# A change to a kernel

A Trainium2 kernel in Tile. Each change is traced through the code before it is run; then its result is given, and at the end why.

## The inputs

From the reference program:

~~~python
D_MODEL = 1024
BATCH = 1
SEQ = 512
DEPTH = 1
CHUNK = 64
HEAD_DIM = 64
N_HEADS_A = 8
N_HEADS_B = 8
WIDTH_A = N_HEADS_A * HEAD_DIM
WIDTH_B = N_HEADS_B * HEAD_DIM
LEFT_CHUNKS = 8
BAND = (LEFT_CHUNKS + 1) * CHUNK
MAX_REL = 128
N_REL = 2 * MAX_REL + 1
SB_BLOCK = 128
N_EXPERTS = 16
N_GROUPS = 4
EXPERTS_PER_GROUP = N_EXPERTS // N_GROUPS
TOP_K = 2
D_EXPERT = 512
ALPHA = (2 * DEPTH) ** 0.25
BETA_INIT = (8 * DEPTH) ** -0.25
LN_EPS = 1e-5
SPLIT_A = 3 * WIDTH_A
SPLIT_B = SPLIT_A + 3 * WIDTH_B
PROJ_COLS = SPLIT_B + 2 * D_MODEL
kernel_name = "hybrid_chunked_relpos_stickbreaking_grouped_moe_deepnorm"
_drawn_inputs = setup_inputs
def setup_inputs(seed: int = 0) -> dict:
    key = jax.random.key(seed)
    ks = jax.random.split(key, 16)
    f32 = jnp.float32
    col_scale = np.ones((PROJ_COLS,), np.float32)
    col_scale[2 * WIDTH_A:3 * WIDTH_A] = BETA_INIT
    col_scale[SPLIT_A + 2 * WIDTH_B:SPLIT_B] = BETA_INIT
    x = jax.random.normal(ks[0], (BATCH, SEQ, D_MODEL), f32)
    w_in = jax.random.normal(ks[1], (DEPTH, D_MODEL, PROJ_COLS), f32) * D_MODEL ** -0.5 * jnp.asarray(col_scale)
    rel_bias = jax.random.normal(ks[2], (DEPTH, N_HEADS_A, N_REL), f32) * 0.1
    w_up_a = jax.random.normal(ks[3], (DEPTH, WIDTH_A, D_MODEL), f32) * WIDTH_A ** -0.5 * BETA_INIT
    w_up_b = jax.random.normal(ks[4], (DEPTH, WIDTH_B, D_MODEL), f32) * WIDTH_B ** -0.5 * BETA_INIT
    w_out = jax.random.normal(ks[5], (DEPTH, D_MODEL, D_MODEL), f32) * D_MODEL ** -0.5 * BETA_INIT
    ln1_g = 1.0 + 0.02 * jax.random.normal(ks[6], (DEPTH, D_MODEL), f32)
    ln1_b = 0.02 * jax.random.normal(ks[7], (DEPTH, D_MODEL), f32)
    w_router = jax.random.normal(ks[8], (D_MODEL, N_EXPERTS), f32) * D_MODEL ** -0.5
    b_router = 0.01 * jax.random.normal(ks[9], (N_EXPERTS,), f32)
    w_gate = jax.random.normal(ks[10], (DEPTH, N_EXPERTS, D_MODEL, D_EXPERT), f32) * D_MODEL ** -0.5 * BETA_INIT
    w_up = jax.random.normal(ks[11], (DEPTH, N_EXPERTS, D_MODEL, D_EXPERT), f32) * D_MODEL ** -0.5 * BETA_INIT
    w_down = jax.random.normal(ks[12], (DEPTH, N_EXPERTS, D_EXPERT, D_MODEL), f32) * D_EXPERT ** -0.5 * BETA_INIT
    ln2_g = 1.0 + 0.02 * jax.random.normal(ks[13], (DEPTH, D_MODEL), f32)
    ln2_b = 0.02 * jax.random.normal(ks[14], (DEPTH, D_MODEL), f32)
    return {"x": x, "w_in": w_in, "rel_bias": rel_bias, "w_up_a": w_up_a, "w_up_b": w_up_b,
            "w_out": w_out, "ln1_g": ln1_g, "ln1_b": ln1_b, "w_router": w_router,
            "b_router": b_router, "w_gate": w_gate, "w_up": w_up, "w_down": w_down,
            "ln2_g": ln2_g, "ln2_b": ln2_b}
def setup_inputs(seed=0):
    import zlib
    import numpy as np
    out = dict(_drawn_inputs(seed))
    spreads = {}
    factors = {'rel_bias': 8.0, 'w_up_a': 4.006, 'b_router': 16.346, 'ln2_g': 7.529, 'ln2_b': 7.885}
    for name, (base, spread) in spreads.items():
        noise = np.random.default_rng([zlib.crc32(name.encode()), seed]).standard_normal(out[name].shape)
        drawn = base * np.exp(spread * noise) if base else spread * noise
        out[name] = __import__('jax').numpy.asarray(drawn.astype(out[name].dtype))
    for name, factor in factors.items():
        out[name] = (out[name] * factor).astype(out[name].dtype)
    return out
~~~

## The kernel

This version passes the check below. Parts that the changes do not touch are left out, as marked.

~~~python
from contextlib import ExitStack
import concourse.bass as bass
import concourse.tile as tile
from concourse import mybir
from concourse._compat import with_exitstack
F32 = mybir.dt.float32
F32R = mybir.dt.float32r
BF = mybir.dt.bfloat16
I32 = mybir.dt.int32
AF = mybir.ActivationFunctionType
OP = mybir.AluOpType
AX = mybir.AxisListType
P = 128
S = 512
D = 1024
KT = D // P
NT = S // P
HD = 64
NE = 16
DE = 512
CAP = 128
ALPHA = 2.0 ** 0.25
EPS = 1e-5
SCALE = HD ** -0.5
NEG = -1.0e30
BIG = 16384
TINY = 2.0 ** -126
NG = 8
NRAW = 23
NRAW3 = 11
AHEAD = 4
GATHERS = ((2, 1),), ((2, 1),), (), ((1, 0), (2, 1))
RAW1 = 2
EARLY = 2
RING = 4
NXG = 2
LASTP = 180
WARM = 8
WARM2 = 8
WARM3 = 4
WARM4 = 2
NWO1 = 2
@with_exitstack
def kernel_body(ctx: ExitStack, tc: tile.TileContext, xT, x, wq, wv, relr, wupa, wupb, wout,
                      ln1g, ln1b, wrt, brt, gbc, wg, wu, wd, ln2g, ln2b, out):
    nc = tc.nc
    PSUM = bass.MemoryType.PSUM
    def sb(name, bufs=1, side="left"):
        return tc.tile_pool(name=name, bufs=bufs, side=side, reuse_waits="tile")
    def ps(name):
        return tc.tile_pool(name=name, bufs=1, space=PSUM, reuse_waits="tile")
    const = ctx.enter_context(sb("const"))
    ring = ctx.enter_context(sb("ring"))
    dram = ctx.enter_context(tc.tile_pool(name="dram", bufs=1, space=bass.MemoryType.DRAM))
    ctx.enter_context(nc.allow_non_contiguous_dma(reason="row layouts"))
    x1d = dram.tile([S, D], F32, name="x1d")
    x1k = dram.tile([S, D], F32, name="x1k")
    jp = const.tile([P, P], I32, name="jp")
    nc.gpsimd.iota(jp, pattern=[[1, P]], base=0, channel_multiplier=-1)
    ident = const.tile([P, P], F32, name="ident")
    nc.vector.tensor_scalar(ident, jp, 0.0, None, op0=OP.is_equal)
    identb = const.tile([P, P], BF, name="identb")
    nc.vector.tensor_scalar(identb, jp, 0.0, None, op0=OP.is_equal)
    sbmask = const.tile([P, P], BF, name="sbmask")
    nc.vector.tensor_scalar(sbmask, jp, 0.0, NEG, op0=OP.is_ge, op1=OP.mult)
    tri = const.tile([P, P], BF, name="tri")
    nc.vector.tensor_scalar(tri, jp, 0.0, None, op0=OP.is_gt)
    mhalf = const.tile([P, 1], F32, name="mhalf")
    nc.gpsimd.memset(mhalf, -0.5)
    ones = const.tile([P, P], BF, name="ones")
    nc.gpsimd.memset(ones, 1.0)
    onesf = const.tile([P, P], F32, name="onesf")
    nc.gpsimd.memset(onesf, 1.0)
    slots = const.tile([P, P], F32, name="slots")
    nc.gpsimd.iota(slots, pattern=[[1, P]], base=1, channel_multiplier=0,
                   allow_small_or_imprecise_dtypes=True)
    off4 = const.tile([P, NT], F32, name="off4")
    nc.gpsimd.iota(off4, pattern=[[-P, NT]], base=1, channel_multiplier=0,
                   allow_small_or_imprecise_dtypes=True)
    c4 = const.tile([P, 4], F32, name="c4")
    nc.gpsimd.iota(c4, pattern=[[-1, 4]], base=4, channel_multiplier=0, allow_small_or_imprecise_dtypes=True)
    tie = const.tile([P, 4, 4], F32, name="tie")
    nc.gpsimd.iota(tie, pattern=[[-1, 4], [1, 4]], base=0, channel_multiplier=0, allow_small_or_imprecise_dtypes=True)
    nc.vector.tensor_scalar(tie, tie, 0.0, -TINY, op0=OP.is_lt, op1=OP.mult)
    tokf = const.tile([P, NT, NE], F32, name="tokf")
    nc.gpsimd.iota(tokf, pattern=[[P, NT], [0, NE]], base=BIG, channel_multiplier=1,
                   allow_small_or_imprecise_dtypes=True)
    part = const.tile([P, 1], BF, name="part")
    nc.gpsimd.iota(part, pattern=[[0, 1]], base=0, channel_multiplier=1, allow_small_or_imprecise_dtypes=True)
    aux = const.tile([P, NT], BF, name="aux")
    nc.gpsimd.iota(aux, pattern=[[P, NT]], base=-BIG, channel_multiplier=0,
                   allow_small_or_imprecise_dtypes=True)
    ordered, pe_order = [False], [False]
    def ko(ins):
        pe = pe_order[0] and ins.ins.engine == mybir.EngineType.PE
        return tc.keep_in_program_order(ins) if ordered[0] or pe else ins
    def split_hi(raw, eng="a"):
        hi = ring.tile([P, 1024], F32R, name="whi", bufs=RING)
        lo = ring.tile([P, 1024], F32R, name="wlo", bufs=RING)
        if eng == "a":
            ko(nc.scalar.activation(hi, raw, AF.Copy))
        else:
            ko(nc.vector.tensor_copy(hi, raw))
        return raw, hi, lo
    def split_lo(raw, hi, lo, eng="v"):
        e = nc.vector if eng == "v" else nc.gpsimd
        ko(e.tensor_tensor(lo, raw, hi.bitcast(F32), op=OP.subtract))
        return hi, lo
    def split(raw, eng="a", leng="v"):
        return split_lo(*split_hi(raw, eng), leng)
    def split_w(src):
        raw = raw1.tile([P, 1024], F32, name="raw", bufs=RAW1)
        nc.sync.dma_start(raw, src)
        return split(raw)
    def busy(o, n):
        for _ in range(n):
            ko(nc.tensor.matmul(o.rearrange("p (k f) -> p k f", k=4), ones, ones[:, None, :].to_broadcast([P, 4, P]),
                                start=True, stop=True))
    def mm3(o, ahi, alo, bhi, blo, start, stop):
        ko(nc.tensor.matmul(o, ahi, bhi, start=start, stop=False))
        ko(nc.tensor.matmul(o, ahi, blo, start=False, stop=False))
        ko(nc.tensor.matmul(o, alo, bhi, start=False, stop=stop))
    e_r1 = ExitStack()
    raw1 = e_r1.enter_context(sb("raw1", side="right"))
    e_o = ExitStack()
    opool = e_o.enter_context(sb("o", side="right"))
    e_x = ExitStack()
    xpool = e_x.enter_context(sb("xt", side="right"))
    e_g = ExitStack()
    gpool = e_g.enter_context(sb("gates", side="right"))
    e_at = ExitStack()
    at = e_at.enter_context(sb("at", side="right"))
    aps = e_at.enter_context(ps("aps"))
    xhi = xpool.tile([P, KT, S], F32R, name="xhi")
    xlo = xpool.tile([P, KT, S], F32R, name="xlo")
    VT = []
    OH = [opool.tile([P, 4, S], F32R, name=f"ohi{b}") for b in range(2)]
    OL = [opool.tile([P, 4, S], F32R, name=f"olo{b}") for b in range(2)]
    def load_x(c, first):
        raw = at.tile([P, 1024], F32, name="xr", bufs=2)
        if c == 0:
            w = raw1.tile([P, 1024], F32, name="raw", bufs=RAW1)
            hi = ring.tile([P, 1024], F32R, name="whi", bufs=RING)
            lo = ring.tile([P, 1024], F32R, name="wlo", bufs=RING)
            parts = [slice(0, 512), slice(512, 1024)]
        else:
            parts = [slice(0, 1024)]
        for k, cs in enumerate(parts):
            n = 2 // len(parts)
            nc.sync.dma_start(raw[:, cs].rearrange("p (k t) -> p k t", k=n),
                              xT[(2 * c + k) * P:(2 * c + k + n) * P].rearrange("(k p) t -> p k t", p=P))
            if c == 0:
                nc.scalar.dma_start(w[:, cs], first[:, cs])
        for k in range(2):
            cs = slice(k * 512, (k + 1) * 512)
            nc.scalar.activation(xhi[:, 2 * c + k], raw[:, cs], AF.Copy)
            nc.vector.tensor_tensor(xlo[:, 2 * c + k], raw[:, cs], xhi[:, 2 * c + k].bitcast(F32), op=OP.subtract)
            if c == 0:
                nc.scalar.activation(hi[:, cs], w[:, cs], AF.Copy)
                nc.vector.tensor_tensor(lo[:, cs], w[:, cs], hi[:, cs].bitcast(F32), op=OP.subtract)
        return (hi, lo) if c == 0 else None
    def values(b):
        VT.append(at.tile([P, NT, 512], F32, name=f"v{b}"))
        acc = [aps.tile([P, 512], F32, name="s" if i < 2 else "tp", bufs=2) for i in range(NT)]
        for c in range(4):
            w = load_x(c, wv[b, c]) if b == 0 else None
            hi, lo = w or split_w(wv[b, c])
            for k in range(2):
                for i in range(NT):
                    kt = 2 * c + k
                    ts = slice(i * P, (i + 1) * P)
                    mm3(acc[i], xhi[:, kt, ts], xlo[:, kt, ts], hi[:, k * 512:(k + 1) * 512],
                        lo[:, k * 512:(k + 1) * 512], kt == 0, kt == KT - 1)
        for i in range(NT):
            nc.scalar.activation(VT[b][:, i], acc[i], AF.Copy)
    def project(col, done, psum=None):
        st = {}
        def step(kt):
            if kt == 0:
                st["w"] = split_w(wq[col])
                st["o"] = psum() if psum else aps.tile([P, S], F32, name="pj", bufs=3)
            hi, lo = st["w"]
            cs = slice(kt * P, (kt + 1) * P)
            mm3(st["o"], hi[:, cs], lo[:, cs], xhi[:, kt], xlo[:, kt], kt == 0, kt == KT - 1)
            if kt == KT - 1:
                done(st["o"])
        return [lambda kt=kt: step(kt) for kt in range(KT)]
    def qk_proj(b, pr):
        heads = [[], []]
        sgn = -SCALE if b == 0 else SCALE
        def q_done(pq):
            for h in range(2):
                hs = slice(h * HD, (h + 1) * HD)
                q = at.tile([P, S], F32R, name="q", bufs=4)
                nc.scalar.activation(q[0:HD], pq[hs], AF.Copy, scale=sgn)
                nc.vector.scalar_tensor_tensor(q[HD:P], pq[hs], sgn, q[0:HD].bitcast(F32),
                                               op0=OP.mult, op1=OP.subtract)
                heads[h].append(q)
        def k_done(pk):
            for h in range(2):
                hs = slice(h * HD, (h + 1) * HD)
                k1 = at.tile([P, S], F32R, name="k1", bufs=4)
                k2 = at.tile([P, S], F32R, name="k2", bufs=4)
                for z in range(2):
                    nc.scalar.activation(k1[z * HD:(z + 1) * HD], pk[hs], AF.Copy)
                for z in range(2):
                    nc.vector.tensor_tensor(k2[z * HD:(z + 1) * HD], pk[hs], k1[0:HD].bitcast(F32),
                                            op=OP.subtract)
                heads[h] += [k1, k2]
        return project(12 * b + pr, q_done), project(12 * b + 4 + pr, k_done), heads
    def scores(hd, i, mask):
        q, k1, k2 = hd
        n = (i + 1) * P
        nn = max(n, 256)
        s = aps.tile([P, S], F32, name="s", bufs=2)
        qs = q[:, i * P:(i + 1) * P]
        ko(nc.tensor.matmul(s[:, :nn], qs, k1[:, :nn], start=True, stop=False))
        ko(nc.tensor.matmul(s[:, :nn], qs, k2[:, :nn], start=False, stop=not mask))
        if mask:
            ko(nc.tensor.matmul(s[:, n - P:n], identb, sbmask, start=False, stop=True))
        return s
    class Head:
        def __init__(self, b, pr, h, hd):
            self.b, self.h, self.head, self.hd = b, h, 2 * pr + h, hd
            self.p, self.off = [], 0
        def S(self, i):
            (self.softmax if self.b == 0 else self.sticks)(i)
        def softmax(self, i):
            if i == 0:
                self.tb = at.tile([P, S], F32, name="bt", bufs=2)
                nc.sync.dma_start(self.tb, relr[self.head])
                nc.gpsimd.tensor_scalar(self.tb, self.tb, -1.0, 1.0, op0=OP.mult, op1=OP.mult)
                nc.gpsimd.memset(self.tb[0:HD, S - HD:S], -NEG)
                self.st = at.tile([P, 3, NT], F32, name="st", bufs=2)
# ... lines 235 to 237 left out
            l = at.tile([P, S], F32, name="l", bufs=2)
            nc.vector.tensor_tensor_reduce(l[:, :n], s[:, :n], self.tb[:, S - n:], scale=1.0, scalar=-NEG,
                                           op0=OP.add, op1=OP.min, accum_out=st[:, 0, i:i + 1])
            p = at.tile([P, S], F32, name="p", bufs=6)
# ... lines 242 to 246 left out
        def sticks(self, i):
            n = (i + 1) * P
            s = scores(self.hd, i, True)
            kp = at.tile([P, S], F32, name="l", bufs=2)
            nc.scalar.activation(kp[:, :n], s[:, :n], AF.Sigmoid, scale=-1.0)
            bt = at.tile([P, S], F32, name="bt", bufs=2)
            nc.scalar.activation(bt[:, :n], s[:, :n], AF.Sigmoid)
            g = at.tile([P, S], F32, name="g", bufs=2)
            nc.vector.tensor_tensor_scan(g[:, :n][:, ::-1], kp[:, :n][:, ::-1], kp[:, :n][:, ::-1],
                                         1.0, op0=OP.mult, op1=OP.bypass)
            p = at.tile([P, S], F32, name="p", bufs=6)
# ... lines 258 to 260 left out
        def T(self, u):
            if u == 0:
                self.pT = at.tile([P, 1280], F32, name="pT", bufs=2)
            tp = aps.tile([P, S], F32, name="tp", bufs=2)
# ... lines 265 to 274 left out
        def V(self, pv):
            hs = slice(self.h * HD, (self.h + 1) * HD)
            cs = slice(self.head * HD, (self.head + 1) * HD)
            off = 0
            for j in range(NT):
                n = S - j * P
                ko(nc.tensor.matmul(pv[hs, j * P:], VT[self.b][:, j, cs], self.pT[:, off:off + n],
                                    start=j == 0, stop=j == NT - 1))
                off += n
    logits = []
    def gate(c, b, g, psum=None):
        def done(pg):
            if phase[0]:
                nc.scalar.activation(g, pg, AF.Sigmoid)
            else:
                nc.scalar.activation(g, pg, AF.Copy)
                logits.append(g)
        return project(24 + 8 * b + c, done, psum)
    early, queue, phase = {}, [], [0]
    for n in range(NG):
        c, b = divmod(n, 2)
        early[c, b] = gpool.tile([P, S], F32, name=f"ge{n}")
        queue += gate(c, b, early[c, b])
    def run(steps, n=KT):
        for f in steps[:n]:
            f()
        del steps[:n]
    pe_order[0] = True
    pairs = [(b, pr) for b in range(2) for pr in range(4)]
    busy(aps.tile([P, S], F32, name="pv", bufs=1), WARM)
# ... lines 305 to 310 left out
    def products(k):
        b, pr = pairs[k // 2]
        if k % 2 == 0:
            pvs.append(aps.tile([P, S], F32, name="pv", bufs=1))
        heads_[k].V(pvs[-1])
        if k % 2:
            nc.scalar.activation(OH[b][:, pr], pvs[-1], AF.Copy)
            nc.vector.tensor_tensor(OL[b][:, pr], pvs[-1], OH[b][:, pr].bitcast(F32), op=OP.subtract)
    pvs = []
    for k in range(2 * len(pairs)):
# ... lines 321 to 325 left out
        H = Head(b, pr, k % 2, heads[k % 2])
        if k % 2 == 0:
            nxt = None
            if k // 2 + 1 < len(pairs):
                Q, K, nxt = qk_proj(*pairs[k // 2 + 1])
                F = [Q, K]
            else:
                F = [queue, queue]
# ... lines 334 to 375 left out
    xn = [raw3.tile([P, D], F32, name=f"raw{NRAW + 8 + i}") for i in range(NT - 1)]
    xn.append(x1p.tile([P, D], F32, name="xn"))
    lnw = x1p.tile([P, 2, D], F32, name="lnw")
    nc.scalar.dma_start(lnw[:, 0], ln1g.to_broadcast([P, D]))
    nc.scalar.dma_start(lnw[:, 1], ln1b.to_broadcast([P, D]))
    wr = mp.tile([P, KT, NE], F32, name="wr")
    nc.scalar.dma_start(wr, wrt.rearrange("(k p) e -> p k e", p=P))
    gb = mp.tile([P, 2, KT], F32, name="gb")
    nc.scalar.dma_start(gb, gbc)
    br = mp.tile([1, NE], F32, name="br")
    nc.scalar.dma_start(br, brt)
    wrb = mp.tile([P, KT, NE], F32, name="wrb")
# ... lines 388 to 391 left out
    MH, ML = ([raw3.tile([P, KT, P], F32R, name=f"raw{NRAW + 2 * i + n}") for i in range(NT)] for n in range(2))
    rsum = mp.tile([P, 2, NE], F32, name="rsum")
# ... lines 394 to 396 left out
    pgb = mps.tile([P, 2, NE], F32, name="tx")
    nc.tensor.matmul(pgb, onesf, rsum, start=True, stop=True)
    gbw = mp.tile([P, 2, NE], F32, name="gbw")
    nc.vector.tensor_copy(gbw, pgb)
    wo = []
    for c2 in range(KT // 2):
        gates = {}
        for c in (2 * c2, 2 * c2 + 1):
            for b in range(2):
                if (c, b) in early:
                    g = early[c, b]
                else:
                    g = mp.tile([P, S], F32, name=f"g{b}", bufs=2)
                    run(gate(c, b, g, lambda: mps.tile([P, S], F32, name="a", bufs=3)))
                gates[c, b] = g
        for b, wup in enumerate((wupa, wupb)):
            hi, lo = split_w(wup[c2])
            for c in (2 * c2, 2 * c2 + 1):
                g = gates[c, b]
                pu = mps.tile([P, S], F32, name="a", bufs=3)
# ... lines 417 to 434 left out
    xgb = [keep.tile([P, D], F32, name=f"xg{j}") for j in range(NXG)]
    loaded, nbig = [], [0]
    nwo = 8 - NWO1
    rota = [*range(nwo, NRAW), *range(nwo)]
    rota += [NRAW + n for n in (0, 1, 2, 3, 8, 4, 5, 6, 9, 7, 10)]
    def slot(n):
        return n if n < nwo else rota[(n - nwo) % len(rota)]
    def place(n, dt=F32):
        return (rawp if n < NRAW else raw3).tile([P, 1024], dt, name=f"raw{n}")
    def big(dt=F32):
        n = slot(nbig[0])
        nbig[0] += 1
        return place(n, dt)
    def load2(src):
        raw = big()
        nc.sync.dma_start(raw, src)
        return raw
# ... lines 452 to 461 left out
    def prefetch(hold=False, queue=nc.sync):
        n = len(loaded)
        if n < len(stream):
            raw = big() if n >= NXG else xgb[n]
            if hold:
                ko(nc.gpsimd.memset(raw[0:1, 0:1], 0.0))
            o = raw if len(stream[n].shape) == 2 else raw.rearrange("p (k f) -> p k f", k=2)
            ko(queue.dma_start(o, stream[n]))
            loaded.append(raw)
    used = []
    def next_w(hi=False, low=None):
        n = len(used)
        k = n % 12
        if hi:
            used.append(n)
            return split_hi(loaded[n])
        pool = n < LASTP and k in (1, 4, 9)
        r = split(loaded[n], "v" if k == 3 and n > 8 else "a", low or ("g" if pool else "v"))
        used.append(n)
        if n >= 4:
            prefetch()
        return r
    po = [mps.tile([P, 512], F32, name="o", bufs=4) for _ in range(NT)]
# ... lines 485 to 492 left out
    stt = [mp.tile([P, 2, 6], F32, name=f"lnst{i}") for i in range(NT)]
    def residual(i, hf, po):
        hs = slice(hf * 512, (hf + 1) * 512)
        ko(nc.vector.scalar_tensor_tensor(xn[i][:, hs], xn[i][:, hs], ALPHA, po, op0=OP.mult, op1=OP.add))
        ko(nc.vector.bn_stats(stt[i][:, hf], xn[i][:, hs]))
    for i in range(NT):
        residual(i, 0, po[i])
    wo = [split(r) for r in wo_raw[4 - NWO1:]]
    for _ in range(NRAW + NXG):
        prefetch()
    def small(name, dt=F32):
        return mp.tile([P, NT, NE], dt, name=name)
    lofs = small("lofs")
    lg = keep.tile([P, NT, NE], F32, name="lg")
    mb = keep.tile([P, NT, NE], BF, name="mb")
    pos = keep.tile([P, NT, NE], F32, name="pos")
    vmax = keep.tile([P, NT], F32, name="vmax")
    rs = keep.tile([P, NT], F32, name="rs")
    idx = keep.tile([P, NE], I32, name="idx")
    lp = mps.tile([P, 2, NT, NE], F32, name="tx")
    mvs = []
    def bc(t, n):
        return t[:, :, None].to_broadcast([P, NT, n])
    xts = {}
    def router_t(i, hf):
        tp = mps.tile([P, 512], F32, name="a", bufs=3)
        for k in range(4):
            kt = 4 * hf + k
            ko(nc.tensor.transpose(tp[:, k * P:(k + 1) * P], xn[i][:, kt * P:(kt + 1) * P], ident))
        xt = xts[i, hf] = mp.tile([P, 512], F32, name=f"g{hf}", bufs=2)
        if hf and i == NT - 1:
            for cs in (slice(0, 256), slice(256, 512)):
                ko(nc.scalar.activation(xt[:, cs], tp[:, cs], AF.Copy))
        else:
            ko(nc.scalar.activation(xt, tp, AF.Copy))
    def router_m(i, hf):
        for k in range(4):
            ko(nc.tensor.matmul(lp[:, hf, i], xts[i, hf][:, k * P:(k + 1) * P], wr[:, 4 * hf + k],
                                start=k == 0, stop=k == 3))
    def norm_stats(i):
        mv = mp.tile([P, 4], F32, name="lnmv", bufs=4)
        mvs.append(mv)
        ko(nc.vector.bn_aggr(mv[:, 0:2], stt[i].rearrange("p a b -> p (a b)")))
        ko(nc.vector.tensor_scalar(mv[:, 1:2], mv[:, 1:2], EPS, None, op0=OP.add))
        ko(nc.gpsimd.tensor_tensor(rs[:, i:i + 1], mv[:, 1:2], mhalf, op=OP.pow))
    def offset_mean(i):
        ko(nc.vector.scalar_tensor_tensor(lofs[:, i], gbw[:, 0], mvs[i][:, 0:1], lp[:, 0, i],
                                          op0=OP.mult, op1=OP.subtract))
    def offsets(i):
        mv = mvs[i]
        ko(nc.vector.tensor_tensor(mv[:, 2:3], mv[:, 1:2], rs[:, i:i + 1], op=OP.mult))
        ko(nc.vector.scalar_tensor_tensor(lofs[:, i], gbw[:, 1], mv[:, 2:3], lofs[:, i],
                                          op0=OP.mult, op1=OP.subtract))
    x1s = xn
    def norm(i):
        mv = mvs[i]
        ko(nc.vector.scalar_tensor_tensor(mv[:, 3:4], mv[:, 0:1], -1.0, rs[:, i:i + 1], op0=OP.mult, op1=OP.mult))
        ko(nc.scalar.activation(xn[i], xn[i], AF.Identity, bias=mv[:, 3:4], scale=rs[:, i:i + 1]))
        for k, op in enumerate((OP.mult, OP.add)):
            for hs in (h0, h1):
                ko(nc.gpsimd.tensor_tensor(xn[i][:, hs], xn[i][:, hs], lnw[:, k, hs], op=op))
    def store(d, i, hs=slice(0, D)):
        ko(nc.sync.dma_start(d[i * P:(i + 1) * P, hs], x1s[i][:, hs]))
    pp = mps.tile([P, NT, NE], F32, name="o", bufs=4)
    def route(i):
# ... lines 558 to 560 left out
        gm, en, og, d, c, rk = (mp.tile([P] + sh, F32, name=n) for n, sh in (
            ("gm", [4]), ("en", [4]), ("og", [4]), ("d", [4, 4, 4]), ("c", [4, 4, 4]), ("rk", [4, 4])))
        kk = mp.tile([P, 1], F32, name="kk")
# ... lines 564 to 573 left out
    def positions(i):
        ko(nc.tensor.matmul(pp[:, i], tri, mb[:, i], start=True, stop=i == 0))
        for j in range(i):
            ko(nc.tensor.matmul(pp[:, i], ones, mb[:, j], start=False, stop=j == i - 1))
        ko(nc.vector.scalar_tensor_tensor(pos[:, i], pp[:, i], 1.0, mb[:, i], op0=OP.add, op1=OP.mult))
    def slot_onehot(e, oh=None, a=0, b=NT):
        if oh is None:
            oh = (ep if e % 3 == 2 else keep).tile([P, NT, P], BF, name=f"oh{e % 3}")
        ko(nc.vector.tensor_tensor(oh[:, a:b], slots[:, None, :].to_broadcast([P, b - a, P]),
                                   pos[:, a:b, e:e + 1].to_broadcast([P, b - a, P]), op=OP.is_equal))
        return oh
    def slot_rows(e, oh, pi):
        for i in range(NT):
            ko(nc.tensor.matmul(pi, oh[:, i], part, start=i == 0, stop=False))
            ko(nc.tensor.matmul(pi, oh[:, i], aux[:, i:i + 1], start=False, stop=i == NT - 1))
    def slot_tables(a, b, ohs, psum, tag):
        n = 3 if ohs else 5
        pi = psum.tile([P, b - a, n], F32, **tag)
        for e in range(a, b):
            oh = ohs[e] if ohs else lateoh.pop(e)
            for i in range(NT):
                ko(nc.tensor.matmul(pi[:, e - a], oh[:, i], wp[:, i, e, :n], start=i == 0, stop=i == NT - 1))
        if not ohs:
            rows = keep.tile([P, b - a, 1], F32, name="rows")
            ko(nc.vector.tensor_reduce(rows, pi[:, :, 3:5], axis=AX.X, op=OP.add))
            ko(nc.vector.tensor_scalar(idx[:, a:b], rows[:, :, 0], float(BIG), None, op0=OP.add))
        ko(nc.vector.tensor_reduce(wsl[:, a:b], pi[:, :, 0:3], axis=AX.X, op=OP.add))
    lateoh = {}
    p2 = {}
    def out_proj(i, a, b):
        ts = slice(i * P, (i + 1) * P)
        if a == 0:
            p2[i] = mps.tile([P, 512], F32, name="o", bufs=4)
        for kt in range(a, b):
            hi, lo = wo[kt // 2]
            ws = slice((kt % 2) * 512, (kt % 2 + 1) * 512)
            mm3(p2[i], MH[i][:, kt], ML[i][:, kt], hi[:, ws], lo[:, ws], kt == 0, kt == KT - 1)
        if b == KT:
            residual(i, 1, p2[i])
    ordered[0] = True
    h0, h1 = slice(0, 512), slice(512, D)
    for i in range(NT):
# ... lines 616 to 644 left out
        if i == 2:
            ohs = [slot_onehot(e, None, 0, 2) for e in range(2)]
        if i < NT - 1:
            for n in range(EARLY + (i == 1)):
# ... lines 649 to 659 left out
    for e in range(2):
        slot_onehot(e, ohs[e], 2, 3)
    ko(nc.vector.scalar_tensor_tensor(x1s[3][:, h0], x1s[3][:, h0], rs[:, 3:4], lnw[:, 1, h0], op0=OP.mult, op1=OP.add))
    ko(nc.scalar.activation(x1s[3][:, h1], x1s[3][:, h1], AF.Copy, scale=rs[:, 3:4]))
# ... lines 664 to 669 left out
    def gather(e):
        ko(nc.gpsimd.indirect_dma_start(
            out=xgb[e % NXG], out_offset=None, in_=x1d,
            in_offset=bass.IndirectOffsetOnAxis(ap=idx[:, e:e + 1], axis=0),
            bounds_check=S - 1, oob_is_err=False))
    pis = []
    for e in range(2):
        slot_onehot(e, ohs[e], 3, 4)
        pis.append(mps.tile([P, 1], F32, name="o", bufs=4))
        slot_rows(e, ohs[e], pis[e])
    for e in range(2):
        ko(nc.vector.tensor_scalar(idx[:, e:e + 1], pis[e], float(BIG), None, op0=OP.add))
    busy(mps.tile([P, 512], F32, name="a", bufs=3), WARM2)
# ... lines 683 to 687 left out
    pr = keep.tile([P, NT, NE], F32, name="pr")
    ko(nc.vector.tensor_tensor(pr, lg, bc(vmax, NE), op=OP.subtract))
    ko(nc.vector.tensor_tensor(pr, pr, bc(rs, NE), op=OP.mult))
    ko(nc.scalar.activation(pr, pr, AF.Exp))
    pc = mps.tile([P, NE], F32, name="o", bufs=4)
    for i in range(NT):
        ko(nc.tensor.matmul(pc, ones, mb[:, i], start=i == 0, stop=i == NT - 1))
    ci = keep.tile([P, 1], I32, name="ci")
    cm = mp.tile([P, 1], F32, name="cm")
# ... lines 697 to 699 left out
    ep = ctx.enter_context(sb("ep"))
    eps_ = ctx.enter_context(ps("eps"))
    for n in range(NRAW3 - NT * EARLY):
        prefetch()
# ... lines 704 to 708 left out
    wet = keep.tile([P, NE, NT], F32, name="wet")
    wp = keep.tile([P, NT, NE, 5], BF, name="wp")
    nc.gpsimd.tensor_copy(wp[:, :, :, 3], part[:, None, :].to_broadcast([P, NT, NE]))
    nc.gpsimd.tensor_copy(wp[:, :, :, 4], bc(aux, NE))
    wsl = keep.tile([P, NE], F32, name="wsl")
    def token_weights():
        sm = ep.tile([P, NT, 1], F32, name="sm")
        rest = wet.rearrange("p e t -> p t e")
        for k, out in enumerate((pr, rest)):
            ko(nc.vector.tensor_reduce(sm, pr, axis=AX.X, op=OP.add))
            ko(nc.vector.reciprocal(sm, sm))
            ko(nc.vector.scalar_tensor_tensor(out, pr, (1.0, 1.0 / ALPHA)[k], sm.to_broadcast([P, NT, NE]),
                                              op0=OP.mult, op1=OP.mult))
            if k == 0:
                ko(nc.vector.tensor_tensor(pr, pr, mb, op=OP.mult))
        for k in range(3):
            ko(nc.vector.tensor_copy(wp[:, :, :, k], rest))
            if k < 2:
                new = ep.tile([P, NT, NE], F32, name=f"rest{k}")
                ko(nc.vector.tensor_tensor(new, rest, wp[:, :, :, k], op=OP.subtract))
                rest = new
    xgt = {}
    def transpose_x(e, hf):
        gh, gl = xgt[e, hf] = [ep.tile([P, 4, P], F32R, name=n, bufs=3) for n in ("gh", "gl")]
        xg = xgb[e % NXG]
        tp = eps_.tile([P, 512], F32, name="tx")
        for k in range(4):
            kt = 4 * hf + k
            ko(nc.tensor.transpose(tp[:, k * P:(k + 1) * P], xg[:, kt * P:(kt + 1) * P], ident))
        t3_ = tp.rearrange("p (k t) -> p k t", k=4)
        ko(nc.scalar.activation(gh, t3_, AF.Copy))
        ko(nc.vector.tensor_tensor(gl, t3_, gh.bitcast(F32), op=OP.subtract))
    def weights():
        return pre.pop(0)[-2:]
    def ahead(**kw):
        if len(used) < len(stream) and len(pre) < RING - 1:
            pre.append(next_w(**kw))
    yhl = []
    def split_y(py, hf, part):
        ws = slice(hf * 512, (hf + 1) * 512)
        if part == 0:
            ko(nc.scalar.activation(yhl[0][:, ws], py[hf], AF.Copy))
            return
        ko(nc.vector.tensor_tensor(yhl[1][:, ws], py[hf], yhl[0][:, ws].bitcast(F32), op=OP.subtract))
    def down(e, hh, hl):
        py = [eps_.tile([P, 512], F32, name=f"py{j}") for j in range(2)]
        def mm(c, hf, hi, lo):
            ws = slice(hf * 512, (hf + 1) * 512)
            mm3(py[hf], hh[:, c], hl[:, c], hi[:, ws], lo[:, ws], c == 0, c == 3)
        if e == NE - 1:
            w4 = []
            for hf in range(2):
                for c in range(4):
                    if hf == 0:
                        w = pre.pop(0)
                        if c > 1:
                            split_lo(*w)
                        w4.append(w[-2:])
                    mm(c, hf, *w4[c])
                    if hf == 0:
                        ahead(hi=True)
                if hf == 0:
                    yhl.extend(big(F32R) for _ in range(2))
                    for part in range(2):
                        split_y(py, 0, part)
            return py
        for c in range(4):
            if e + 2 < NE and c in (0, 2):
                transpose_x(e + 2, c // 2)
            hi, lo = weights()
            for hf in range(2):
                mm(c, hf, hi, lo)
            ahead()
        y = ep.tile([P, D], F32, name="y")
        for hf in range(2):
            ko(nc.scalar.activation(y[:, hf * 512:(hf + 1) * 512], py[hf], AF.Copy))
        ko(nc.gpsimd.indirect_dma_start(
            out=x1d, out_offset=bass.IndirectOffsetOnAxis(ap=idx[:, e:e + 1], axis=0),
            in_=y, in_offset=None, bounds_check=S - 1, oob_is_err=False, compute_op=OP.add))
    def general():
        names = [slot(nbig[0] + n) for n in range(6)]
        nbig[0] += 6
        def at_(n, shape=None):
            t = place(names[n])
            return t if shape is None else t[:, :shape[0] * shape[1]].rearrange("p (k t) -> p k t", k=shape[0])
        with tc.If(cnt > CAP):
            ov = ep.tile([P, NT, NE], F32, name="ov")
            nc.vector.tensor_scalar(ov, pos, float(CAP), -float(BIG), op0=OP.is_gt, op1=OP.mult)
            nc.vector.tensor_tensor(ov, ov, tokf, op=OP.add)
            oi = ep.tile([P, NE, NT], I32, name="oi")
            nc.vector.tensor_copy(oi.rearrange("p e t -> p t e"), ov)
            oid = dram.tile([P, NE, NT], I32, name="oid")
            nc.gpsimd.dma_start(oid, oi)
            wed = dram.tile([P, NE, NT], F32, name="wed")
            nc.gpsimd.dma_start(wed, wet)
            with tc.For_i(0, NE, 1) as ei:
                oe = ep.tile([P, 1, NT], I32, name="oe")
                nc.gpsimd.dma_start(oe, oid[:, bass.ds(ei, 1)])
                we = ep.tile([P, 1, NT], F32, name="we")
                nc.gpsimd.dma_start(we, wed[:, bass.ds(ei, 1)])
                for i in range(NT):
                    xi = at_(0)
                    nc.gpsimd.dma_start(xi, x1k[i * P:(i + 1) * P])
                    gx = at_(1, (KT, P))
                    for hf in range(2):
                        tp = eps_.tile([P, 512], F32, name="tx")
                        for k in range(4):
                            kt = 4 * hf + k
                            nc.tensor.transpose(tp[:, k * P:(k + 1) * P], xi[:, kt * P:(kt + 1) * P], ident)
                        nc.vector.tensor_copy(gx[:, 4 * hf:4 * hf + 4], tp.rearrange("p (k t) -> p k t", k=4))
                    gu = [eps_.tile([P, DE], F32, name=f"py{j}") for j in range(2)]
                    for w, src in enumerate((wg, wu)):
                        for c in range(4):
                            wt = at_(2 + c % 2, (2, DE))
                            nc.gpsimd.dma_start(wt, src[bass.ds(ei, 1), 2 * c * P:(2 * c + 2) * P].rearrange(
                                "o (k p) f -> p (o k) f", p=P))
                            for k in range(2):
                                kt = 2 * c + k
                                nc.tensor.matmul(gu[w], gx[:, kt], wt[:, k], start=kt == 0, stop=kt == KT - 1)
                    hg = at_(4)[:, :DE]
                    nc.scalar.activation(hg, gu[0], AF.Silu)
                    nc.vector.tensor_tensor(hg, hg, gu[1], op=OP.mult)
                    tp = eps_.tile([P, 512], F32, name="tx")
                    for k in range(4):
                        nc.tensor.transpose(tp[:, k * P:(k + 1) * P], hg[:, k * P:(k + 1) * P], ident)
                    ht = at_(1, (4, P))
                    nc.vector.tensor_copy(ht, tp.rearrange("p (k t) -> p k t", k=4))
                    y = at_(5)
                    for hf in range(2):
                        yp = eps_.tile([P, 512], F32, name="th")
                        for c in range(2):
                            wt = at_(2 + c % 2, (2, 512))
                            nc.gpsimd.dma_start(wt, wd[bass.ds(ei, 1), 2 * c * P:(2 * c + 2) * P,
                                                       hf * 512:(hf + 1) * 512].rearrange(
                                                           "o (k p) f -> p (o k) f", p=P))
                            for k in range(2):
                                nc.tensor.matmul(yp, ht[:, 2 * c + k], wt[:, k],
                                                 start=c + k == 0, stop=c + k == 2)
                        nc.scalar.activation(y[:, hf * 512:(hf + 1) * 512], yp, AF.Copy,
                                             scale=we[:, 0, i:i + 1])
                    nc.gpsimd.indirect_dma_start(
                        out=x1d, out_offset=bass.IndirectOffsetOnAxis(ap=oe[:, 0, i:i + 1], axis=0),
                        in_=y, in_offset=None, bounds_check=S - 1, oob_is_err=False,
                        compute_op=OP.add)
    def hidden_last():
        hh = ep.tile([P, 4, P], F32R, name="hh")
        hl = ep.tile([P, 4, P], F32R, name="hl")
        tps = []
        for z in range(2):
            hs = slice(z * 256, (z + 1) * 256)
            ko(nc.vector.scalar_tensor_tensor(h[:, hs], pgu[1][:, hs], wsl[:, NE - 1:], h[:, hs],
                                              op0=OP.mult, op1=OP.mult))
            tps.append(eps_.tile([P, 2, P], F32, name=("th", "tx")[z]))
            for k in range(2):
                ko(nc.tensor.transpose(tps[z][:, k], h[:, hs][:, k * P:(k + 1) * P], ident))
            ko(nc.scalar.activation(hh[:, 2 * z:2 * z + 2], tps[z], AF.Copy))
        split_lo(*pre[1])
        for z in range(2):
            ks = slice(2 * z, 2 * z + 2)
            ko(nc.vector.tensor_tensor(hl[:, ks], tps[z], hh[:, ks].bitcast(F32), op=OP.subtract))
        return hh, hl
    def hidden_t(h):
        tp = eps_.tile([P, 512], F32, name="th")
        for k in range(4):
            ko(nc.tensor.transpose(tp[:, k * P:(k + 1) * P], h[:, k * P:(k + 1) * P], ident))
        hh = ep.tile([P, 4, P], F32R, name="hh")
        hl = ep.tile([P, 4, P], F32R, name="hl")
        t3_ = tp.rearrange("p (k t) -> p k t", k=4)
        ko(nc.scalar.activation(hh, t3_, AF.Copy))
        ko(nc.vector.tensor_tensor(hl, t3_, hh.bitcast(F32), op=OP.subtract))
        return hh, hl
    lnw2, base = [], []
    def final_select():
        sel = big(F32R)[:, :S]
        gid = ep.tile([P, NT + 1], F32, name="gid")
        ko(nc.vector.tensor_copy(gid[:, NT:], idx[:, NE - 1:]))
        ko(nc.vector.tensor_scalar(gid[:, :NT], off4, gid[:, NT:], None, op0=OP.add))
        for i in range(NT):
            ko(nc.vector.tensor_scalar(sel[:, i * P:(i + 1) * P], slots, gid[:, i:i + 1], None, op0=OP.is_equal))
        return sel
    def final_loads():
        for i in range(NT):
            base.append(big())
            nc.sync.dma_start(base[i], x1d[i * P:(i + 1) * P])
        lnw2.extend(big() for _ in range(2))
    transpose_x(0, 0)
    for e in range(NE):
        pgu = [eps_.tile([P, DE], F32, name=n, bufs=2) for n in ("pg", "pu")]
        for c in range(8):
            if c == 2 and e:
                hid = hidden_t(h)
            if e == 0 and c in (2, 4, 6):
                transpose_x(c // 4, c // 2 % 2 if c < 4 else c // 2 % 2)
            if c == AHEAD and e:
                down(e - 1, *hid)
            late = e + 3 < NE
            if e == 0 and c == 1:
                token_weights()
            if e == 0 and c == 3:
                slot_tables(0, 2, ohs, eps_, dict(name="th"))
                for n in (2, 3):
                    lateoh[n] = slot_onehot(n)
            if e == 0 and c == 5:
                slot_tables(2, 4, {}, eps_, dict(name="th"))
            if c == 6 and late and e:
                slot_tables(e + 3, e + 4, {}, eps_, dict(name="th"))
            hi, lo = weights()
            gh, gl = xgt[e, c // 4]
            for k in range(2):
                kt = c // 2 * 2 + k
                ws = slice(k * 512, (k + 1) * 512)
                mm3(pgu[c % 2], gh[:, kt % 4], gl[:, kt % 4], hi[:, ws], lo[:, ws], kt == 0, kt == KT - 1)
            last = e == NE - 1
            if c == (6 if last else 7):
                h = ep.tile([P, DE], F32, name="h")
                ko(nc.scalar.activation(h, pgu[0], AF.Silu))
            if c == 7 and not last:
                ko(nc.vector.scalar_tensor_tensor(h, pgu[1], wsl[:, e:e + 1], h, op0=OP.mult, op1=OP.mult))
            ahead(hi=last and c > 5)
            if e == NE - 1 and c == 1:
                sel = final_select()
            if c == 3 and e and late:
                lateoh[e + 3] = slot_onehot(e + 3)
            for n in GATHERS[e % 4]:
                if c == (n[1] if e else 5) and e + n[0] < NE:
                    gather(e + n[0])
            if last and c == 5:
                ordered[0] = False
                general()
                ordered[0] = True
                final_loads()
    busy(eps_.tile([P, 512], F32, name="py1"), WARM3)
    hid = hidden_last()
    busy(eps_.tile([P, 512], F32, name="py1"), WARM4)
    py = down(NE - 1, *hid)
    pf, xos = {}, []
    mvs = [ep.tile([P, 8], F32, name="mv", bufs=4) for _ in range(NT)]
    sqs = [big() for _ in range(2)]
    def combine(i, hf):
        ws = slice(hf * 512, (hf + 1) * 512)
        if hf == 0:
            pf[i, hf] = eps_.tile([P, 512], F32, name=("pg", "pu")[i % 2], bufs=2)
        else:
            pf[i, hf] = eps_.tile([P, 512], F32, name=("th", "tx", "py0", "py1")[i])
        for n in range(2):
            ko(nc.tensor.matmul(pf[i, hf], sel[:, i * P:(i + 1) * P], yhl[n][:, ws], start=n == 0, stop=n == 1))
    def norm_add(i, hf):
        ws = slice(hf * 512, (hf + 1) * 512)
        mv = mvs[i]
        ko(nc.vector.tensor_tensor_reduce(base[i][:, ws], pf[i, hf], base[i][:, ws], scale=1.0, scalar=0.0,
                                          op0=OP.add, op1=OP.add, accum_out=mv[:, hf:hf + 1]))
        if hf == 0:
            ko(nc.gpsimd.tensor_scalar(mv[:, 5:6], mv[:, 0:1], -2.0 / D, 1.0, op0=OP.mult, op1=OP.mult))
    def norm_mean(i):
        mv = mvs[i]
        ko(nc.gpsimd.tensor_scalar(mv[:, 2:3], mv[:, 0:1], mv[:, 1:2], -1.0 / D, op0=OP.add, op1=OP.mult))
    def norm_square(i, hf):
        mv = mvs[i]
        ws = slice(hf * 512, (hf + 1) * 512)
        ko(nc.scalar.activation(sqs[i % 2][:, ws], base[i][:, ws], AF.Square, bias=mv[:, 5:6],
                                accum_out=mv[:, 3 + hf:4 + hf]))
        if hf == 1:
            ko(nc.scalar.activation(mv[:, 6:7], mv[:, 5:6], AF.Square, bias=mv[:, 2:3], scale=-1.0))
    def norm_gain(i):
        xos.append(big())
        ko(nc.vector.scalar_tensor_tensor(xos[i], base[i], mvs[i][:, 2:3], lnw2[0], op0=OP.add, op1=OP.mult))
    def norm_dev(i):
        mv = mvs[i]
        ko(nc.gpsimd.tensor_scalar(mv[:, 3:4], mv[:, 3:4], mv[:, 4:5], 1.0 / D, op0=OP.add, op1=OP.mult))
        ko(nc.gpsimd.tensor_scalar(mv[:, 3:4], mv[:, 3:4], mv[:, 6:7], EPS / ALPHA ** 2, op0=OP.subtract, op1=OP.add))
        ko(nc.gpsimd.tensor_tensor(mv[:, 7:8], mv[:, 3:4], mhalf, op=OP.pow))
    def norm_out(i, hf, eng):
        xo = xos[i]
        ws = slice(hf * 512, (hf + 1) * 512)
        rstd = mvs[i][:, 7:8]
        if eng == "g":
            ko(nc.scalar.activation(xo[:, ws], xo[:, ws], AF.Copy, scale=rstd))
            ko(nc.gpsimd.tensor_tensor(xo[:, ws], xo[:, ws], lnw2[1][:, ws], op=OP.add))
        else:
            ko(nc.vector.scalar_tensor_tensor(xo[:, ws], xo[:, ws], rstd, lnw2[1][:, ws], op0=OP.mult, op1=OP.add))
        ko((nc.scalar if i == 1 else nc.sync).dma_start(out[i * P:(i + 1) * P, ws], xo[:, ws]))
    for src, t in zip((ln2g, ln2b), lnw2):
        ko(nc.vector.memset(t[0:1, 0:1], 0.0))
        nc.sync.dma_start(t, src.to_broadcast([P, D]))
    for i in range(NT):
        combine(i, 0)
    split_y(py, 1, 0)
    norm_add(0, 0)
    split_y(py, 1, 1)
    for i in range(NT):
        combine(i, 1)
    norm_square(0, 0)
    norm_add(1, 0)
    norm_square(1, 0)
    norm_add(2, 0)
    norm_add(0, 1)
    norm_mean(0)
    norm_square(0, 1)
    norm_add(3, 0)
    norm_add(1, 1)
    norm_mean(1)
    norm_dev(0)
    norm_square(1, 1)
    norm_gain(0)
    norm_dev(1)
    norm_add(2, 1)
    norm_mean(2)
    norm_out(0, 0, "g")
    norm_square(2, 0)
    norm_gain(1)
    norm_square(2, 1)
    norm_add(3, 1)
    norm_mean(3)
    norm_dev(2)
    norm_out(0, 1, "g")
    norm_square(3, 0)
    norm_square(3, 1)
    norm_out(1, 1, "v")
    norm_gain(2)
    norm_gain(3)
    norm_dev(3)
    norm_out(1, 0, "g")
    for i in (2, 3):
        for hf in range(2):
            norm_out(i, hf, "v")
def kernel(x, w_in, rel_bias, w_up_a, w_up_b, w_out, ln1_g, ln1_b, w_router, b_router,
           w_gate, w_up, w_down, ln2_g, ln2_b):
    import numpy as np
    import concourse.bacc as bacc
    from concourse.bass_utils import run_bass_kernel_spmd
    c = np.ascontiguousarray
    x2 = x[0]
    w = w_in[0]
    wq = c(w.reshape(KT, P, 40, P).transpose(2, 1, 0, 3)).reshape(40, P, 1024)
    wv = np.stack([w[:, 1024:1536], w[:, 2560:3072]])
    wv = c(wv.reshape(2, 4, 2, P, 512).transpose(0, 1, 3, 2, 4)).reshape(2, 4, P, 1024)
    rel = np.clip(384 + np.arange(P)[:, None] - np.arange(S)[None, :], -128, 128) + 128
    relr = c(rel_bias[0][:, rel])
    def up(a):
        return c(a[0].reshape(4, P, 4, 256).transpose(2, 1, 0, 3)).reshape(4, P, 1024)
    wo = c(w_out[0].reshape(4, 2, P, 2, 512).transpose(3, 0, 2, 1, 4)).reshape(2, 4, P, 1024)
    host = {
        "xT": c(x2.T), "x": c(x2), "wq": wq, "wv": wv, "relr": relr, "wupa": up(w_up_a),
        "wupb": up(w_up_b), "wout": wo, "ln1g": c(ln1_g), "ln1b": c(ln1_b), "wrt": c(w_router),
        "brt": c(b_router.reshape(1, NE)),
        "gbc": c(np.stack([ln1_g.reshape(KT, P).T, ln1_b.reshape(KT, P).T], axis=1)), "wg": c(w_gate[0]), "wu": c(w_up[0]), "wd": c(w_down[0]),
        "ln2g": c(ln2_g), "ln2b": c(ln2_b),
    }
    nc = bacc.Bacc("TRN2", target_bir_lowering=False, num_devices=1)
    arrays, args = {}, []
    for name, a in host.items():
        arrays[f"in_{name}_dram"] = a
        args.append(nc.dram_tensor(f"in_{name}_dram", a.shape, mybir.dt.from_np(a.dtype),
                                   kind="ExternalInput").ap())
    args.append(nc.dram_tensor("out_0_dram", (S, D), F32, kind="ExternalOutput").ap())
    with tile.TileContext(nc, schedule_with_timeline_sim=True) as tc:
        kernel_body(tc, *args)
    r = run_bass_kernel_spmd(nc, [arrays], core_ids=[0])
    return r.results[0]["out_0_dram"].reshape(1, S, D)
~~~

## The check

Each version is built for the chip and then run in the instruction-level simulator with its race detector on. The run must end, and the outputs must be finite and agree with the reference within bounds. A version can fail by a data race, a semaphore race, a deadlock, NaN or inf, wrong values, a read of memory that it has not written, or a refusal by the build. The simulator fills memory that was never written with NaN and refuses most reads of bytes that still belong to an earlier tile. Tile gives a tile its slot at its first write; tiles of one tag take their slots in the order in which the code first writes them, while other ready work may be reordered; a deadlock over slots is found when the kernel is built. The race detector takes semaphore waits and drains, with what follows from them, as order. Queue order serves between TensorE's matmuls and transposes, except in the row-tile case below; on another engine it does not order a compute instruction's write after an earlier compute instruction's read, whatever the distance. It also counts as data races, when nothing orders them, two engines on one PSUM bank and 32-partition quadrant, reads included; two matmuls from different row tiles of one tiling mode into one bank and quadrant; and two Pool instructions in which different Q7 cores both read or both write the same 16 partitions, the cores being counted from each operand's start partition. A wait on an engine's compute instruction covers its earlier compute instructions. Most reads of SBUF or PSUM bytes last written under another tensor's name are refused, padding included.

## Change 1, to the kernel above

~~~diff
--- before.py
+++ after.py
@@ -26,14 +26,14 @@
 BIG = 16384
 TINY = 2.0 ** -126
 NG = 8
-NRAW = 23
+NRAW = 22
 NRAW3 = 11
 AHEAD = 4
-GATHERS = ((2, 1),), ((2, 1),), (), ((1, 0), (2, 1))
+GATHERS = ((3, 0),), (), ((2, 3), (3, 3)), ((3, 0),)
 RAW1 = 2
 EARLY = 2
 RING = 4
-NXG = 2
+NXG = 3
 LASTP = 180
 WARM = 8
 WARM2 = 8
@@ -901,7 +901,7 @@
                 transpose_x(c // 4, c // 2 % 2 if c < 4 else c // 2 % 2)
             if c == AHEAD and e:
                 down(e - 1, *hid)
-            late = e + 3 < NE
+            late = e + 4 < NE
             if e == 0 and c == 1:
                 token_weights()
             if e == 0 and c == 3:
@@ -910,8 +910,8 @@
                     lateoh[n] = slot_onehot(n)
             if e == 0 and c == 5:
                 slot_tables(2, 4, {}, eps_, dict(name="th"))
-            if c == 6 and late and e:
-                slot_tables(e + 3, e + 4, {}, eps_, dict(name="th"))
+            if c == (6 if e else 7) and late:
+                slot_tables(e + 4, e + 5, {}, eps_, dict(name="th"))
             hi, lo = weights()
             gh, gl = xgt[e, c // 4]
             for k in range(2):
@@ -927,10 +927,10 @@
             ahead(hi=last and c > 5)
             if e == NE - 1 and c == 1:
                 sel = final_select()
-            if c == 3 and e and late:
-                lateoh[e + 3] = slot_onehot(e + 3)
-            for n in GATHERS[e % 4]:
-                if c == (n[1] if e else 5) and e + n[0] < NE:
+            if c == (3 if e else 5) and late:
+                lateoh[e + 4] = slot_onehot(e + 4)
+            for n in GATHERS[e % 4] if e else ((2, 5), (3, 6)):
+                if c == n[1] and e + n[0] < NE:
                     gather(e + n[0])
             if last and c == 5:
                 ordered[0] = False
~~~

### Trace

1. The diff, hunk by hunk.
 - `NRAW` 23 → 22: one tile fewer of [P,1024] F32 among `raw{n}` of `rawp`. The `raw3` names start at `raw22`, and `rota` has 22+11 = 33 entries instead of 34.
 - `GATHERS`: new (distance, c) pairs, indexed by `e % 4`.
 - `NXG` 2 → 3: `xgb` gains `xg2` in `keep`. `prefetch` sends stream chunks 0..2 to `xgb`, and `gather` and `transpose_x` index by `e % 3`.
 - `late = e + 4 < NE`.
 - `slot_tables(e + 4, e + 5, ...)` at c 6, or at c 7 for e 0. It touches PSUM tag `th`, `rows`, `idx` and `wsl`.
 - `lateoh[e + 4]` at c 3, or at c 5 for e 0: tags `oh0..oh2`. The gathers of e 0 become `((2, 5), (3, 6))`.

2. The weight ring. Question: does the new modulus overwrite a chunk still to be split? `nwo` = 6, so the expert chunks begin at big number 6, slot 6. Chunk n ≥ 3 has number n+3. `for _ in range(NRAW + NXG)` runs 25 times in both versions: 3 into `xgb`, 22 into numbers 6..27, which are slots 6..21 and then 0..5. Number 28 gives `rota[22]` = NRAW+0, the first `raw3` slot. The order of the early `raw3` slots is therefore unchanged relative to the prefetch calls. Slots 0..5 last held the `wo_raw` chunks, whose splits, the last of them in `wo = [split(r) ...]`, come before those prefetches.

3. Steady state. If 38 chunks are loaded before the loop (25 + 9 + 1 + 3; part of those lines is left out), `next_w` of n = 4 loads chunk 38. Its number is 41, rota index 35 % 33 = 2, slot 8, last held by chunk 5. The old ring had chunk 4 there. Chunk 5 is split by the next `next_w`, so its readers are later in the program. In the middle, n = 100 loads chunk 134 over chunk 101. At the end, n = 157 loads chunk 191 over chunk 158. Each load waits for the split in the next `next_w`, and that split does not depend on the load, so the tighter lag closes no cycle.

4. The tail of the ring. Chunk 191 has number 194. `final_select` takes 195 (rota index 24), `general` takes 196..201 (25..30), `base` 202..205 (31, 32, 0, 1), `lnw2` 206, 207, `yhl` 208, 209, `sqs` 210, 211 and `xos` 212..215 (8..11). The holder of 215 was number 182, chunk 179, a `wu` chunk of expert 15 that the matmuls at e 15, c 3 have consumed. `sel` would be reused only at number 228, never reached. No two late tiles share a slot, and `slot` maps names above 21 to `raw3` consistently with `place`.

5. `xgb[2]` carries a weight chunk first. Question: does `gather(2)` destroy chunk 2 before its split, or leave rows unwritten when indices are out of range? `gather(2)` comes at e 0, c 5; `weights()` has by then popped chunk 2 (used at c 2), so its splits are already issued. The `dma_start(o, stream[n])` writes all 128 rows and 1024 columns of `xg2` under that same tile. A slot with an index at or above S leaves finite weight data. Its expert output is dropped by `bounds_check=S - 1, oob_is_err=False`, and `final_select` compares against real row numbers only. No NaN reaches an output.

6. The gather list, run by hand. e 0: 2 (c 5), 3 (c 6). e 1: none. e 2: 4 and 5 (c 3). e 3: 6 (c 0). e 4: 7 (c 0). e 5: none. e 6: 8, 9. e 7: 10. e 8: 11. e 10: 12, 13. e 11: 14. e 12: 15. At e 14 and 15 the sum reaches 16 or more and is refused. The printed lines show 2..15 once each. The gathers of 0 and 1 lie in left-out lines; the printed preparation of `idx` before them is literal, `for e in range(2)`.

7. The indices. Tables 0,1: `idx` from the earlier loop. Tables 2,3: e 0, c 5, ahead of the gather code in the same trip. Table 4: e 0, c 7. Table 5: e 1, c 6. Table 6: e 2, c 6. Table 7: e 3, c 6. Gathers 4 and 5 at e 2 c 3, 6 at e 3 c 0, 7 at e 4 c 0 all follow their tables. Gather 8 at e 6 follows its table at e 4. Last: table 15 at e 11 c 6, gather 15 at e 12 c 0. `late` is true through e 11, so table 15 exists for `wsl[:, NE - 1:]` and `idx[:, NE - 1:]`.

8. One-hots. `lateoh[4]` is made at e 0 c 5, after the pop of 2 and 3, and popped at c 7. `lateoh[5]` is made at e 1 c 3 and popped at c 6; `lateoh[15]` at e 11 likewise. Every pop has its key. Tag `oh1` for expert 4 last held `ohs[1]`, read by `slot_tables(0, 2, ohs, ...)` at c 3. Tag `oh0` for 3 follows the same reads. Expert 5 takes `oh2` after expert 2's pop. Each VectorE write waits for TensorE reads earlier in the program.

9. PSUM `th` at e 0: tables at c 3, 5 and now 7, then `hidden_t` at e 1 c 2. One buffer, used in sequence; the `tensor_reduce` reads end before the next first write, since that write waits on the tile's release. The matmuls write [P,1,5] in fp32 with `start=i == 0`, a single accumulation group. `rows` is reused under its tag the same way. `wp`, needed here, was written by the two `nc.gpsimd.tensor_copy` before the loop (columns 3 and 4) and by `token_weights()` at c 1 (columns 0 to 2).

10. Reuse of `xgb`. Question: does a gather overwrite rows not yet transposed? Expert x ≥ 2 is transposed in `down(x-2)` at e = x-1, c 4. Gather 3 into `xg0`: expert 0 transposed by c 2. Gather 4 into `xg1`: expert 1 by e 0 c 6. Gather 5 into `xg2` at e 2: expert 2 at e 1. Gather 6 into `xg0` at e 3: expert 3 at e 2 c 4. Gather 7 into `xg1` at e 4 c 0: expert 4 at e 3 c 4. Gather 8 into `xg2` at e 6: expert 5 at e 4. Gather 11 into `xg2` at e 8: expert 8 at e 7. Gather 15 into `xg0` at e 12: expert 12 at e 11. All close, and each gather precedes its own transposes (7: gathered e 4, transposed e 6).

11. The dangerous part: `x1d` is both source of gathers and target of `compute_op=OP.add`. A gather must precede any add into its tokens' rows. `EXPERTS_PER_GROUP` = 4, and the kernel's old schedule rests on a token staying in one group; `route` is partly left out. Scatter 0 is at e 1 c 4; gathers 2 and 3 are now at e 0. Scatter 4 is at e 5 c 4; gather 7 is at e 4 c 0. Scatter 8 is at e 9; gather 11 at e 8. Scatter 12 is at e 13; gather 15 at e 12. No gather crosses a scatter of its own group.

12. DMA order. The Trainium skill's DMA page says that queue position does not order two DMAs, only the completion semaphore does. `x1d` is one tile, so gathers against scatters get generated waits. Gather 4 waits for scatter 0, scatter 1 waits for gathers 4 and 5. All are earlier in the in-order Pool stream, so no cycle arises.

13. Space. `keep` grows by 4096 bytes per partition and `rawp` shrinks by 4096. The pools' opening lines are left out, so no total can be formed; with both live in the expert phase the sum is unchanged.

14. Weighing. No fault was found. The riskiest new access is `gather(7)` at e 4 c 0 into `xg1`: it is closed by the transposes of 4 at e 3 c 4, by `idx` 7 at e 3 c 6, and by scatter 4 coming only at e 5 c 4. What remains is space placement and left-out uses of `NXG` or `NRAW`. The forecast is a pass.

Verdict before the run: it passes the check (chance of passing: 87 in 100).

### Result

The version passed the check.

## Why change 1 passed

A near version read memory that it had not written, or went out of bounds:

~~~text
RuntimeError: Attempt to read data for sbuf tensor idx_3309 (id: 543) accessed memory that's potentially conflicting with
  - xr_218 (line 140, id: 44)
~~~

From that version to this one:

~~~diff
--- before.py
+++ after.py
@@ -30,5 +30,5 @@
 NRAW3 = 11
 AHEAD = 4
-GATHERS = ((3, 0),), ((3, 0),), ((2, 3), (3, 3)), ()
+GATHERS = ((3, 0),), (), ((2, 3), (3, 3)), ((3, 0),)
 RAW1 = 2
 EARLY = 2
@@ -902,5 +902,5 @@
             if c == AHEAD and e:
                 down(e - 1, *hid)
-            late = e + 3 < NE
+            late = e + 4 < NE
             if e == 0 and c == 1:
                 token_weights()
@@ -911,6 +911,6 @@
             if e == 0 and c == 5:
                 slot_tables(2, 4, {}, eps_, dict(name="th"))
-            if c == 6 and late and e:
-                slot_tables(e + 3, e + 4, {}, eps_, dict(name="th"))
+            if c == (6 if e else 7) and late:
+                slot_tables(e + 4, e + 5, {}, eps_, dict(name="th"))
             hi, lo = weights()
             gh, gl = xgt[e, c // 4]
@@ -928,8 +928,8 @@
             if e == NE - 1 and c == 1:
                 sel = final_select()
-            if c == 3 and e and late:
-                lateoh[e + 3] = slot_onehot(e + 3)
-            for n in GATHERS[e % 4]:
-                if c == (n[1] if e else 5) and e + n[0] < NE:
+            if c == (3 if e else 5) and late:
+                lateoh[e + 4] = slot_onehot(e + 4)
+            for n in GATHERS[e % 4] if e else ((2, 5), (3, 6)):
+                if c == n[1] and e + n[0] < NE:
                     gather(e + n[0])
             if last and c == 5:
~~~

The easiest place to break is a gather that runs ahead of its row indices. `gather(e)` reads `idx[:, e:e + 1]`, which for experts 4 and up only `slot_tables` writes. Here `slot_tables(e + 4, e + 5, ...)` writes column 4 at e 0 c 7, column 5 at e 1 c 6, and so on to column 15 at e 11 c 6. The gathers come later: 4 and 5 at e 2 c 3, 6 at e 3 c 0, 7 at e 4 c 0, 15 at e 12 c 0.

The near version kept `slot_tables(e + 3, e + 4, ...)` at c 6 but gathered with `(3, 0)`. At e 1 c 0 it called `gather(4)`, while column 4 was written only at e 1 c 6. The message, a read of `idx_3309` over bytes of `xr_218`, fits that. It does not name the column, so column 4 is likely. The rule is the checker's: it refuses most reads of bytes that still belong to an earlier tile.

The near list also gathered 4, 8 and 12 twice each and never gathered 2, 6, 10 or 14. That fault was not run on its own; the new list covers 2 to 15 once each.

`xgb` reuse holds too: expert 4 leaves `xg1` in the transposes at e 3 c 4, before `gather(7)`. Each group's last gather precedes its first scatter: 7 at e 4 c 0, scatter 4 at e 5 c 4.

On a chip. No chip run of this version is shown, and a pass in the simulator leaves that open.

The trace in hindsight. The forecast was right. Step 7 decided it, by setting each table's trip against its gather's trip; step 6 showed that 2 to 15 are each gathered once, and step 10 closed the reuse of three `xgb` tiles. Step 3's 38 chunks rested on left-out lines, as it said, and so did step 11's premise that a token stays in one group. The pass settles step 13's open doubt about space: the build placed everything.

To carry over. When gathers are moved earlier or their distances changed, list for every expert the trip that writes its index column, the trip that gathers it and the trip that frees its buffer, and check that each expert is gathered exactly once.
